# A change to a kernel

A Trainium2 kernel in raw Bass. Each change is traced through the code before it is run; then its result is given, and at the end why.

## The inputs

From the reference program:

~~~python
D_MODEL = 1024
BATCH = 1
SEQ = 256
DEPTH = 1
N_MEM = 256
D_MIX = D_MODEL
HEAD_DIM = 64
NSA_HEADS = 8
NSA_KV_HEADS = 2
NSA_WIDTH = NSA_HEADS * HEAD_DIM
NSA_KV_WIDTH = NSA_KV_HEADS * HEAD_DIM
CONV_WIDTH = D_MIX - NSA_WIDTH
CONV_K = 3
CMP_LEN = 32
CMP_STRIDE = 16
CMP_HIDDEN = 256
SEL_LEN = 64
N_SEL = 16
WINDOW = 512
Q_BLK = 128
ROPE_THETA = 10000.0
XATTN_HEADS = 4
XATTN_HEAD_DIM = D_MODEL // XATTN_HEADS
N_EXPERTS = 32
TOP_K = 4
D_FF = D_MODEL
SWIGLU_LIMIT = 7.0
SWIGLU_ALPHA = 1.702
MOE_BLK = 128
RMS_EPS = 1e-5
NEG_INF = -1e30
FORCED = 1e30
IN_SIZES = (NSA_WIDTH, NSA_KV_WIDTH, NSA_KV_WIDTH, NSA_KV_WIDTH, NSA_KV_WIDTH, NSA_KV_WIDTH, NSA_KV_WIDTH, 3 * NSA_HEADS, CONV_WIDTH, CONV_WIDTH, CONV_WIDTH)
IN_COLS = NSA_WIDTH + 6 * NSA_KV_WIDTH + 3 * NSA_HEADS + 3 * CONV_WIDTH
kernel_name = 'hymba_nsa_shortconv_moe_block'
~~~

The reference program's inputs, by name, type and shape:

~~~text
x: float32 [1, 256, 1024]
mem: float32 [1, 256, 1024]
positions: int32 [1, 256]
g_mix_norm: float32 [1, 1024]
w_mix_in: float32 [1, 1024, 2840]
cmp_pos_k: float32 [1, 32, 64]
cmp_pos_v: float32 [1, 32, 64]
cmp_w1_k: float32 [1, 2048, 256]
cmp_b1_k: float32 [1, 256]
cmp_w2_k: float32 [1, 256, 64]
cmp_w1_v: float32 [1, 2048, 256]
cmp_b1_v: float32 [1, 256]
cmp_w2_v: float32 [1, 256, 64]
conv_w: float32 [1, 3, 512]
g_nsa_out: float32 [1, 512]
g_conv_out: float32 [1, 512]
w_mix_out: float32 [1, 1024, 1024]
g_xattn_norm: float32 [1, 1024]
g_mem_norm: float32 [1, 1024]
w_xq: float32 [1, 1024, 1024]
w_xkv: float32 [1, 1024, 2048]
w_xo: float32 [1, 1024, 1024]
g_moe_norm: float32 [1, 1024]
w_router: float32 [1, 1024, 32]
b_router: float32 [1, 32]
w_gate_up: float32 [1, 32, 1024, 2048]
b_gate_up: float32 [1, 32, 2048]
w_down: float32 [1, 32, 1024, 1024]
b_down: float32 [1, 32, 1024]
g_final: float32 [1024]
~~~

## The kernel

This version passes the check below. Parts that the changes do not touch are left out, as marked.

~~~python
import math
import numpy as np
import concourse.bass as bass
from concourse import mybir
from contextlib import ExitStack
F32 = mybir.dt.float32
F32R = mybir.dt.float32r
BF16 = mybir.dt.bfloat16
I32 = mybir.dt.int32
ALU = mybir.AluOpType
ACT = mybir.ActivationFunctionType
AX = mybir.AxisListType.X
# ... lines 13 to 15 left out
S = 256
# ... lines 17 to 23 left out
CC = CONVW // P
# ... lines 25 to 27 left out
E = 32
FF = 1024
# ... lines 30 to 45 left out
    def link(ins, sem=None):
        sem = default if sem is None else sem
        key = id(sem)
        count[key] = count.get(key, 0) + 1
        ins.then_inc(sem, 1)
        eng.wait_ge(sem, count[key])
    return link
def trunk(nc, x, mem, positions, g_mix_norm, w_mix_in, cmp_pos_k, cmp_pos_v, cmp_w1_k, cmp_b1_k,
          cmp_w2_k, cmp_w1_v, cmp_b1_v, cmp_w2_v, conv_w, g_nsa_out, g_conv_out, w_mix_out,
          g_xattn_norm, g_mem_norm, w_xq, w_xkv, w_xo, g_moe_norm, w_router, b_router, w_gate_up,
          b_gate_up, w_down, b_down, g_final, inv_freq, out):
    ctx = ExitStack()
    with ctx:
        def sb(name, shape, dt=F32):
            return ctx.enter_context(nc.sbuf_tensor(name, shape, dt))
        def sem(name):
            return ctx.enter_context(nc.semaphore(name))
        with ExitStack() as early:
            def parts(name, shape):
                return early.enter_context(nc.sbuf_tensor(name, shape, F32R))
# ... lines 66 to 71 left out
        XM = sb("XM", [P, 4096])
        MK = sb("MK", [P, 2048 + SMALL])
        convT = sb("convT", [P, CC, S])
        A = sb("A", [P, 8192])
        H = sb("H", [P, T, D])
        XMT = sb("XMT", [P, 4096])
        QK = sb("QK", [P, 4096])
        for part, whole in ((QK_p, QK), (R_p, R), (XM_p, XM), (MK_p, MK), (convT_p, convT), (A_p, A), (H_p, H), (XMT_p, XMT)):
            assert nc.lookup_mloc(part).addr == nc.lookup_mloc(whole).addr
        XS_p, MV_p = XM_p[:, 0:2048], XM_p[:, 2048:4096]
        XS = XM[:, 0:2048].rearrange("p (t n) -> p t n", t=T)
        KT = XM[:, 2048:4096].rearrange("p (k n) -> p k n", k=KC)
# ... lines 84 to 86 left out
        xtf, mtf = XMT[:, 0:2048], XMT[:, 2048:4096]
        XT = xtf.rearrange("p (k n) -> p k n", k=KC)
        ROW_AT = [(R, R_p, kc * ROWC) for kc in range(6)] + [(R, R_p, 22528), (A, A_p, ROWB * ROWC)]
# ... lines 90 to 95 left out
        w_a = A[:, :].rearrange("p (k n) -> p k n", k=KC)
        w_c1 = A[:, :].rearrange("p (v m n) -> p v m n", v=2, m=MC)
        small = 2048
        def early_sb(shape, dt=F32):
            nonlocal small
            n = math.prod(shape[1:])
            flat = MK[0:shape[0], small:small + n]
# ... lines 103 to 106 left out
            if len(shape) == 3:
                return flat.rearrange("p (a b) -> p a b", a=shape[1])
            if len(shape) == 4:
                return flat.rearrange("p (a b c) -> p a b c", a=shape[1], b=shape[2])
# ... lines 111 to 125 left out
        QA, KA = QK[:, 0:2048], QK[:, 2048:4096]
# ... lines 127 to 148 left out
        xsf = XM[:, 0:2048]
# ... lines 150 to 153 left out
        def unit_raw(u):
            q, kc = u // KC, u % KC
            if u >= UNITS:
                return A, kc * D + (q - 7) * BANK
            if q < 3:
                return R, 10240 + kc * 3 * CONVW + (0, 2, 1)[q] * CONVW
            return (R if q < 5 else A), kc * D + ((q - 3) % 2) * BANK
        def raw(u):
# ... lines 162 to 177 left out
        cvw = convT[:].rearrange("p c n -> p (c n)")
# ... lines 179 to 181 left out
        conv_y = convT[:]
# ... lines 183 to 187 left out
        hx = early[:, 1280:1400]
        hy = early[:, 1400:1520]
        hTf = early[:, 1520:1640]
        hT = hTf.rearrange("p (c v n) -> p v c n", v=2, c=2)
        fold = early[:, 1640:1704].rearrange("p (v n) -> p v n", v=2)
        k_rows = A[:, 0:2048].rearrange("p (t n) -> p t n", t=T)
        Pb = tail[:, 0:2048].rearrange("p (b g k n) -> p b g k n", b=2, g=2, k=2)
        PTc = tail[:, 3072:3584]
        Pcf = tail[:, 3584:4096]
        Pc = Pcf.rearrange("p (a c) -> p a c", c=32)[:, :, 0:NCMP]
        PT = [tail[:, 4096 + 2048 * g:6144 + 2048 * g].rearrange("p (b j n) -> p b j n", b=4, j=J) for g in range(G)]
        gsr = early_sb([P, 4])
        gm_rows = early_sb([KC, P])
        wo_lo = R_p[:, 0:8192].rearrange("p (k n) -> p k n", k=KC)
        wo_hi = R_p[:, 8192:16384].rearrange("p (k n) -> p k n", k=KC)
        mix_hi = [XS_p[:, (1 - part) * 1024:(2 - part) * 1024].rearrange("p (c n) -> p c n", c=4) for part in range(2)]
        mix_lo = [R_p[:, 16384 + 2048:16384 + 3072].rearrange("p (c n) -> p c n", c=4),
                  convT_p[:, :].rearrange("p (c n) -> p c n", c=4)]
        MIX_BANKS = [[(6, 7), (4, 5)], [(6, 7), (0, 1)]]
        MIX_ORDER = [4, 5, 6, 7, 0, 1, 2, 3]
        MIX_AT = {4: [4, 5], 5: [6, 7], 6: [2, 3], 7: [0, 1]}
        U_FIRST = 2
        U_AT = {0: 6, 1: 3, 2: 5, 3: 4, 4: 4, 5: 4, 6: 4}
        U_AHEAD = 5
        KV_AFTER = {0: 0, 2: 2, 4: 4, 6: 6}
        assert U_FIRST + sum(U_AT.values()) == 4 * KC
        P2 = xsf.rearrange("p (t h n) -> p t h n", t=T, h=XH)
        qT2 = QA[:, :].rearrange("p (t c n) -> p t c n", t=T, c=KC)
        oT2 = mtf.rearrange("p (t c n) -> p t c n", t=T, c=KC)
        h_hi = XMT_p[:, 0:2048].rearrange("p (k n) -> p k n", k=KC)
        h_lo = XMT_p[:, 2048:4096].rearrange("p (k n) -> p k n", k=KC)
# ... lines 219 to 228 stand in the diff
        hT_b, selT_b, orow_b = sgm.rearrange("p (c n) -> p c n", c=4), gcl[:, 0:S], hmf
        junk = [A[:, 6144:7168], A[:, 6144:7168]]
        early_junk = convT[:].rearrange("p c n -> p (c n)")
        cvf = convT[:].rearrange("p c n -> p (c n)")
        xgT = cvf[:, 0:512].rearrange("p (m n) -> p m n", m=KC)
        selT = cvf[:, 512:768]
        selx = cvf[:, 768:896].rearrange("p (t n) -> p t n", t=T)
        ROW = ROUNDS * E
        keys = mkf[:, 0:T * ROW].rearrange("p (t c) -> p t c", t=T)
        gtab = mkf[:, 256:320].rearrange("p (t c) -> p t c", t=T)
        selg = mkf[:, 320:576].rearrange("p (t n) -> p t n", t=T)
        iot = mkf[:, 576:704]
        bdiff = cvf[0:96, 896:960]
        bsel = cvf[0:96, 960:992].bitcast(BF16)
        lead = cvf[0:96, 992:992 + E]
        rank = mkf[:, 1480:1480 + SLOTS]
        lg = mkf[:, 1552:1616].rearrange("p (t e) -> p t e", t=T)
        top = mkf[:, 1616:1632].rearrange("p (t e) -> p t e", t=T)
        gt = mkf[:, 1632:1696].rearrange("p (t e) -> p t e", t=T)
        eq = mkf[:, 1696:1760].rearrange("p (t e) -> p t e", t=T)
        cum = mkf[:, 1760:1824].rearrange("p (t e) -> p t e", t=T)
        need = mkf[:, 1824:1826]
        gex = mkf[:, 1826:1890].rearrange("p (t e) -> p t e", t=T)
        gsum = mkf[:, 1890:1892]
        gneg = mkf[:, 1892:1894]
        zer = mkf[:, 1894:1926]
        cmx = mkf[0:1, 704:705]
        token = mkf[0:1, 705:705 + SPARE + 1]
        koff = mkf[:, 2030:2030 + ROUNDS]
        flg = sb("flg", [1, ROUNDS], I32)
        tri = ra[:, 0:P]
        xg_rows = rb[0:4, 0:256]
        late = ring[9]
        gfin = late[:, 0:D]
        g_xgT = late[:, 1024:1536].rearrange("p (m n) -> p m n", m=KC)
        g_selx = late[:, 1536:1664].rearrange("p (t n) -> p t n", t=T)
        g_selg = late[:, 1664:1920].rearrange("p (t n) -> p t n", t=T)
        g_bsel = late[0:96, 1920:1952].bitcast(BF16)
        ps = ctx.enter_context(nc.psum_tensor("ps", [P, 8 * BANK], F32))
        def bank(i, n=1):
            return ps[:, i * BANK:(i + n) * BANK]
        G_BANK, U_BANK, O_BANK, X_BANK, Y_BANK = 0, 1, 2, 3, 4
        act_xhi, dve_xlo, act_rhi, dve_rlo, pe_rk, pe_xmT = (sem("act_xhi"), sem("dve_xlo"), sem("act_rhi"), sem("dve_rlo"),
                                                             sem("pe_rk"), sem("pe_xmT"))
        pe_unit, act_uhi, dve_ulo = sem("pe_unit"), sem("act_uhi"), sem("dve_ulo")
        act_cb, dve_u, pe_ubT, pe_kT = (sem("act_cb"), sem("dve_u"), sem("pe_ubT"),
                                                      sem("pe_kT"))
        ld_x, ld_mem, ld_prm, ld_misc, ld_pos = [sem(f"ld_x{i}") for i in range(T)], sem("ld_mem"), sem("ld_prm"), sem("ld_misc"), sem("ld_pos")
        ld_row = [sem(f"ld_row{i}") for i in range(5)]
# ... lines 278 to 289 stand in the diff
        pe_prm, dve_prm, dve_eps = sem("pe_prm"), sem("dve_prm"), sem("dve_eps")
        dve_rope = sem("dve_rope")
        act_rows = sem("act_rows")
        dve_rem, act_trig = sem("dve_rem"), sem("act_trig")
        dve_cnv, dve_kT = sem("dve_cnv"), sem("dve_kT")
        act_cy = sem("act_cy")
        act_whi, pool_wlo, act_thi, dve_tlo = sem("act_whi"), sem("pool_wlo"), sem("act_thi"), sem("dve_tlo")
        act_qkT = sem("act_qkT")
        pe_cT, dve_blk = sem("pe_cT"), sem("dve_blk")
        pe_hid, act_hid, dve_hx, act_hs, dve_hT = (sem("pe_hid"), sem("act_hid"),
                                                           sem("dve_hx"), sem("act_hs"), sem("dve_hT"))
        dve_ckv = sem("dve_ckv")
        dve_cx, act_ce, dve_cp = sem("dve_cx"), sem("act_ce"), sem("dve_cp")
        act_kv = sem("act_kv")
        pe_sc, dve_sx, act_e, dve_p, pe_pt, act_pt = (sem("pe_sc"), sem("dve_sx"), sem("act_e"), sem("dve_p"),
                                                     sem("pe_pt"), sem("act_pt"))
        dve_sm = sem("dve_sm")
        pe_pv, act_osq = sem("pe_pv"), sem("act_osq")
        pe_ss, act_sst, pe_mo, dve_h1 = sem("pe_ss"), sem("act_sst"), sem("pe_mo"), sem("dve_h1")
        pe_two, dve_two, act_two = sem("pe_two"), sem("dve_two"), sem("act_two")
        act_sp, dve_sp = sem("act_sp"), sem("dve_sp")
        act_rt, dve_rt = sem("act_rt"), sem("dve_rt")
        pe_s2, dve_m2, act_e2, dve_sum2 = sem("pe_s2"), sem("dve_m2"), sem("act_e2"), sem("dve_sum2")
        pe_xo, dve_h2 = sem("pe_xo"), sem("dve_h2")
        pe_lg, dve_ng, act_gx, dve_g, pe_cnt, dve_flg = (sem("pe_lg"), sem("dve_ng"), sem("act_gx"), sem("dve_g"),
                                                        sem("pe_cnt"), sem("dve_flg"))
        arrived = [sem(f"arrived{i}") for i in range(RING)]
        freed = sem("freed")
        m_selx, m_selg, m_bsel, m_gath, m_xg = sem("m_selx"), sem("m_selg"), sem("m_bsel"), sem("m_gath"), sem("m_xg")
        m_gcl, m_swi, m_sg, m_h = sem("m_gcl"), sem("m_swi"), sem("m_sg"), sem("m_h")
        m_tr, m_hT, m_sgT, m_sTc, m_bias, m_o = (sem("m_tr"), sem("m_hT"), sem("m_sgT"), sem("m_sTc"), sem("m_bias"),
                                                 sem("m_o"))
# ... lines 322 to 335 left out
        TWO = {x: n + 1 for n, x in enumerate([
            ("h1T", 0), ("h1T", 1), ("q", 0), ("qT", 0), ("q", 1), ("qT", 1), ("pT", 0), ("pv", 0),
            ("pT", 1), ("oT", 0), ("pv", 1), ("oT", 1), ("h2T", 0), ("h2T", 1), ("h2T", 2)])}
        EVICT = {x: n + 1 for n, x in enumerate(x for x in TWO if x[0] != "h1T")}
# ... lines 340 to 359 left out
        with nc.Block() as block:
            @block.sync
            def _(sp):
# ... lines 363 to 371 left out
                for r, v in rows:
                    n = v.shape[0] // P
# ... lines 374 to 380 left out
                for v, w in enumerate((cmp_pos_k, cmp_pos_v)):
# ... lines 382 to 391 left out
                for v, w in enumerate((cmp_w1_k, cmp_w1_v)):
# ... lines 393 to 395 left out
                sp.wait_ge(pe_unit, UNITS_V)
                nsa = w_mix_out[0, 0:NSA, :].rearrange("(g j d) n -> g j d n", g=G, j=J)
                for g in range(G):
                    for j in range(J):
                        sp.dma_start(w_out[g * HD:(g + 1) * HD, j, :], nsa[g, j]).then_inc(ld_out, 16)
                sp.dma_start(w_out[:, J:J + CC, :], chunked(w_mix_out[0, NSA:D, :])).then_inc(ld_out, 16)
                sp.wait_ge(pe_kT, 4)
                sp.dma_start(w_a, chunked(w_xq[0])).then_inc(ld_q2, 16)
                sp.wait_ge(pe_ss, 2)
                sp.wait_ge(pe_mo, 2 * T)
                for n in range(2):
                    sp.dma_start(w_o2[:, n], chunked(w_xo[0, :, n * BANK:(n + 1) * BANK])).then_inc(ld_o2, 16)
                def fill(e, j, slot):
                    if j < GU_FILLS:
                        src = w_gate_up[0, e, j * 2 * P:(j + 1) * 2 * P, :].rearrange("o (p c) n -> p (o c n)", c=2)
                    else:
                        f = (j - GU_FILLS) * 4 * P
                        src = w_down[0, e, f:f + 4 * P, :].rearrange("o (p c) n -> p (o c n)", c=4)
                    return sp.dma_start(ring[slot], src)
                for n, (k, j) in enumerate(STREAM):
                    if n == FILLS * A_EXP + 2:
                        sp.wait_ge(dve_flg, 1)
                        more = sp.value_load(flg[0:1, 1:2], min_val=0, max_val=1)
                        with sp.If(more > 0):
                            with sp.Fori(0, ROUNDS - 1) as r:
                                on = sp.value_load(flg[0:1, bass.ds(r + 1, 1)], min_val=0, max_val=1)
                                with sp.If(on > 0):
                                    with sp.Fori(0, E) as e:
                                        for i in range(FILLS):
                                            sp.wait_ge(g_freed, r * (E * FILLS) + e * FILLS + i + 1)
                                            fill(bass.ds(e, 1), i, spare_slot(i)).then_inc(g_arr[i % SPARE], 16)
# ... lines 427 to 443 stand in the diff
                        sp.wait_ge(pe_lg, T)
                    if n == 10:
                        sp.wait_ge(pe_cnt, T + 1)
                        sp.wait_ge(m_bsel, 1)
                    if n >= RING:
                        sp.wait_ge(freed, n - RING + 1)
                    if n == FILLS * E - 1:
                        f = (j - GU_FILLS) * 4 * P
                        halves = w_down[0, k:k + 1, f:f + 4 * P, :].rearrange("o (p h c) n -> p h (o c n)", h=2, c=2)
                        sp.dma_start(ring[ring_slot(k, j)][:, 0:2 * D], halves[:, 0]).then_inc(arrived[ring_slot(k, j)], 16)
                        sp.dma_start(ring[ring_slot(k, j)][:, 2 * D:4 * D], halves[:, 1]).then_inc(ld_last, 16)
                    else:
                        fill(slice(k, k + 1), j, ring_slot(k, j)).then_inc(arrived[ring_slot(k, j)], 16)
                sp.wait_ge(freed, FILLS * A_EXP + GU_FILLS + 2)
                sp.dma_start(gfin, g_final.rearrange("(a n) -> a n", a=1).to_broadcast([P, D])).then_inc(ld_end, 16)
                for i in range(2 * T):
                    t, cols = i // 2, slice(i % 2 * BANK, (i % 2 + 1) * BANK)
                    sp.wait_ge(f_out, i + 1)
                    sp.dma_start(out_v[:, t, cols], H[:, t, cols]).then_inc(st_out, 16)
                sp.wait_ge(st_out, 16 * 2 * T)
            @block.gpsimd
            def _(pool):
                link = links(pool, pool_seq)
                link(nc.gpsimd.memset(ident[:], 0.0))
                nc.gpsimd.affine_select(out=ident[:], in_=ident[:], compare_op=ALU.not_equal, fill=1.0, base=0,
                                        pattern=[[-1, P]], channel_multiplier=1).then_inc(pool_cst, 1)
                nc.gpsimd.memset(ones[:], 1.0).then_inc(pool_cst, 1)
                link(nc.gpsimd.memset(mask[:], 0.0))
                nc.gpsimd.affine_select(out=mask[:], in_=mask[:], compare_op=ALU.is_ge, fill=NEG, base=P,
                                        pattern=[[-1, S]], channel_multiplier=1).then_inc(pool_cst, 1)
                link(nc.gpsimd.memset(cmask[:], 0.0))
                nc.gpsimd.affine_select(out=cmask[:], in_=cmask[:], compare_op=ALU.is_ge, fill=NEG,
                                        base=-(CLEN - 1), pattern=[[P, T], [-CSTR, NCMP]],
                                        channel_multiplier=1).then_inc(pool_cst, 1)
                link(nc.gpsimd.memset(valid[:], 1.0))
                nc.gpsimd.affine_select(out=valid[:], in_=valid[:], compare_op=ALU.is_ge, fill=0.0,
                                        base=-(CLEN - 1), pattern=[[P, T]], channel_multiplier=1).then_inc(pool_cst, 1)
                def weight_low(i):
                    c = MIX_ORDER[i]
                    pool.wait_ge(act_whi, i + 1)
                    nc.gpsimd.tensor_tensor(wo_lo[:, c, :], w_out[:, c, :], wo_hi[:, c, :], ALU.subtract).then_inc(pool_wlo, 1)
                pool.wait_ge(pe_unit, UNITS_X)
                nc.gpsimd.memset(blkf, 0.0).then_inc(pool_cst, 1)
                nc.gpsimd.memset(Pcf, 0.0).then_inc(pool_cst, 1)
                i = 0
                for n in range(T * J):
# ... lines 490 to 499 stand in the diff
                for part in range(3):
                    link(nc.gpsimd.iota(bdiff[part * E:(part + 1) * E], pattern=[[0, SLOTS]], base=0, channel_multiplier=1,
                                        allow_small_or_imprecise_dtypes=True), pool_moe)
                link(nc.gpsimd.iota(lead, pattern=[[1, E]], base=0, channel_multiplier=0,
                                    allow_small_or_imprecise_dtypes=True), pool_moe)
                link(nc.gpsimd.memset(zer, 0.0), pool_moe)
                link(nc.gpsimd.iota(rank, pattern=[[1, SLOTS]], base=1, channel_multiplier=0,
                                    allow_small_or_imprecise_dtypes=True), pool_moe)
                link(nc.gpsimd.iota(koff, pattern=[[-SLOTS, ROUNDS]], base=-1, channel_multiplier=0,
                                    allow_small_or_imprecise_dtypes=True), pool_moe)
# ... lines 510 to 516 stand in the diff
                def root(t, src, junk):
                    link(nc.scalar.activation(junk, src, ACT.Square, accum_out=ss[:, t:t + 1]))
                    return nc.scalar.activation(rst[:, t:t + 1], ss[:, t:t + 1], ACT.Sqrt, bias=eps[:], scale=1.0 / D)
                act.dma_start(gm_rows[:], g_mix_norm[0].rearrange("(k n) -> k n", n=P)).then_inc(ld_gain, 16)
                act.wait_ge(dve_eps, 1)
                link(nc.scalar.activation(rst[:, 0:1], eps[:], ACT.Sqrt))
                def x_high(b):
                    if b == 0:
                        act.wait_ge(dve_prm, 1)
                    act.wait_ge(pe_xmT, b + 1)
                    for a in range(2):
                        c = 2 * b + a
                        nc.scalar.activation(x_hi[:, c, :], bank(3 + 4 * (b % 2))[:, a * S:(a + 1) * S], ACT.Copy,
                                             scale=gmx[:, c:c + 1]).then_inc(act_xhi, 1)
                def row_high(kc):
                    act.wait_ge(ld_row[ROW_GROUP[kc][0]], 16 * ROW_GROUP[kc][1])
                    if kc >= ROWB:
                        act.wait_ge(pe_rk, kc - ROWB + 1)
                    base, _, at = ROW_AT[kc]
                    for n, w in ((0, BANK), (1, BANK), (2, ROWC - 2 * BANK)):
                        nc.scalar.copy(row_hi[kc % ROWB][:, n * BANK:n * BANK + w], base[:, at + n * BANK:at + n * BANK + w]
                                       ).then_inc(act_rhi, 1)
                def unit_high(u):
                    q, kc = u // KC, u % KC
                    if q < 3:
                        act.wait_ge(ld_cnv[CNV_GROUP[kc][0]], 16 * CNV_GROUP[kc][1])
                    elif q < 5:
                        act.wait_ge(ld_xv, 16)
                    elif q < 7:
                        act.wait_ge(ld_xk, 16)
                    else:
                        act.wait_ge(ld_q2, 16)
# ... lines 549 to 551 left out
                    if u >= UNITS:
                        nc.scalar.activation(high(u), raw(u), ACT.Copy, scale=prm[:, R_XA + kc:R_XA + kc + 1]).then_inc(act_uhi, 1)
                    else:
                        nc.scalar.copy(high(u), raw(u)).then_inc(act_uhi, 1)
# ... lines 556 to 576 left out
                for v, w in enumerate((cmp_w2_k, cmp_w2_v)):
# ... lines 578 to 580 left out
                def rows_out(t):
                    pr = bank(4 * t, 3)
                    nc.scalar.copy(kraw[:, t], pr[:, NSA:NSA + 768].rearrange("p (k n) -> p k n", k=3)[:, :, 0:P]).then_inc(act_rows, 1)
# ... lines 584 to 631 left out
                nc.scalar.copy(qT[:, 0:2, :].rearrange("p a n -> p (a n)"), bank(0)).then_inc(act_qkT, 1)
                nc.scalar.copy(qT[:, 2:4, :].rearrange("p a n -> p (a n)"), bank(4)).then_inc(act_qkT, 1)
                nc.scalar.copy(kT.rearrange("p a n -> p (a n)"), bank(2)).then_inc(act_qkT, 1)
# ... lines 635 to 657 left out
                def pt_out(n):
# ... lines 659 to 662 left out
                    for g in range(G):
                        nb = 2 * (t + 1)
                        nc.scalar.copy(PT[g][:, 0:nb, j, :], bank(4 + g)[:, 0:nb * P].rearrange("p (b n) -> p b n", b=nb)
                                       ).then_inc(act_pt, 1)
                def hidden_out():
                    act.wait_ge(pe_hid, 1)
                    nc.scalar.copy(hid, bank(3)[:, 0:CHID]).then_inc(act_hid, 1)
# ... lines 670 to 675 left out
                def cmp_out():
                    act.wait_ge(pe_hid, 5)
                    nc.scalar.copy(PTc, bank(3)).then_inc(act_ce, 1)
                def weight_high(i):
# ... lines 680 to 685 left out
                    nc.scalar.copy(wo_hi[:, c, :], w_out[:, c, :]).then_inc(act_whi, 1)
# ... lines 687 to 738 left out
                def split_high(what, t, dst):
                    act.wait_ge(pe_two, TWO[what, t])
                    for h in range(2):
                        nc.scalar.copy(dst[:, 4 * h:4 * h + 4, :], bank(4 * t + h).rearrange("p (c n) -> p c n", c=4)).then_inc(act_sp, 1)
# ... lines 743 to 750 left out
                for u in range(UNITS + 4, UNITS + 8):
                    unit_high(u)
                for t in range(T):
                    act.wait_ge(dve_h1, T + t + 1)
                    root(t, H[:, t, :], sq_junk[t]).then_inc(act_rt, 1)
                    split_high("h1T", t, h_hi[:, :, t * P:(t + 1) * P])
                    for u in range(*((UNITS + 8, UNITS + 14), (UNITS + 14, UNITS + 16))[t]):
                        unit_high(u)
                link(nc.scalar.activation(smx[:, 0, 0:1], eps[:], ACT.Exp))
                act.wait_ge(dve_rt, 1)
                second("q", 0, 3, XS[:, 0, BANK:D], rst[:, 0:1])
                second("qT", 0, 1, last_half(qT2, 0))
                act.wait_ge(dve_rt, 2)
                second("q", 1, 7, XS[:, 1, BANK:D], rst[:, 1:2])
                def exps2(t):
                    act.wait_ge(dve_m2, t + 1)
                    act.wait_ge(pe_two, TWO["qT", t])
                    for h in range(XH):
                        nc.scalar.activation(P2[:, t, h, :], bank(4 * t + 2, 2)[:, h * S:(h + 1) * S], ACT.Exp,
                                             bias=cnm[:, XH * t + h:XH * t + h + 1], scale=XD ** -0.5,
                                             accum_out=csm[:, XH * t + h:XH * t + h + 1]).then_inc(act_e2, 1)
                second("qT", 1, 5, last_half(qT2, 1))
                def pv_second(t):
                    act.wait_ge(pe_two, TWO["pv", t])
                    act.wait_ge(dve_sum2, t + 1)
                    for h in (2, 3):
                        ins = nc.scalar.activation(XS[:, t, h * XD:(h + 1) * XD], bank(4 * t + 3)[:, (h - 2) * XD:(h - 1) * XD],
                                                   ACT.Copy, scale=csm[:, XH * t + h:XH * t + h + 1])
                    ins.then_inc(act_two, 1)
                exps2(0)
                second("pT", 0, 1, P2T[:, 0, 2:4].rearrange("p h m n -> p (h m n)"))
                exps2(1)
# ... lines 783 to 795 stand in the diff
                    root(t, H[:, t, :], junk[t]).then_inc(act_rt, 1)
                    if t == 0:
                        second_gain("h2T", t, R_MOE)
                for t in range(T):
                    act.wait_ge(dve_ng, t + 1)
                    nc.scalar.activation(gex[:, t, :], lg[:, t, :], ACT.Exp, bias=gneg[:, t:t + 1]).then_inc(act_gx, 1)
                act.wait_ge(m_gath, 1)
                nc.scalar.copy(hmf, bank(X_BANK)).then_inc(m_xr, 1)
                def expert(k):
                    act.wait_ge(m_gcl, k + 1)
                    nc.scalar.activation(sgm, gcl, ACT.Sigmoid, scale=ALPHA).then_inc(m_sg, 1)
                    if k + 1 < E:
                        act.wait_ge(m_gath, k + 2)
                        nc.scalar.copy(hmf, bank(X_BANK)).then_inc(m_xr, 1)
                    act.wait_ge(m_tr, k + 1)
                    nc.scalar.copy(hmf, bank(O_BANK)).then_inc(m_hT, 1)
                    act.wait_ge(freed, FILLS * (k + 1))
                    nc.scalar.copy(orow, bank(O_BANK)).then_inc(m_o, 1)
                for k in range(A_EXP):
                    expert(k)
                act.wait_ge(dve_flg, 1)
                more = act.value_load(flg[0:1, 1:2], min_val=0, max_val=1)
                with act.If(more > 0):
                    with act.Fori(0, ROUNDS - 1) as r:
                        on = act.value_load(flg[0:1, bass.ds(r + 1, 1)], min_val=0, max_val=1)
                        with act.If(on > 0):
                            with act.Fori(0, E) as e:
                                act.wait_ge(g_gath, r * (2 * E) + e * 2 + 1)
                                nc.scalar.copy(hmf, bank(X_BANK)).then_inc(g_sg, 1)
                                act.wait_ge(g_gcl, r * E + e + 1)
                                nc.scalar.activation(sgm, gcl, ACT.Sigmoid, scale=ALPHA).then_inc(g_sg, 1)
                                act.wait_ge(g_tr, r * E + e + 1)
                                nc.scalar.copy(hmf, bank(O_BANK)).then_inc(g_hT, 1)
                                act.wait_ge(g_freed, r * (E * FILLS) + e * FILLS + FILLS + SPARE)
                                nc.scalar.copy(orow, bank(O_BANK)).then_inc(g_o, 1)
# ... lines 831 to 833 left out
                nc.scalar.copy(hmf, bank(X_BANK)).then_inc(m_xr, 1)
                act.wait_ge(m_tr, A_EXP + 1)
                nc.scalar.copy(hmf, bank(O_BANK)).then_inc(m_hT, 1)
# ... lines 837 to 840 left out
                nc.scalar.copy(sgm, bank(X_BANK)).then_inc(m_hT, 1)
                act.wait_ge(freed, DN_A)
                nc.scalar.copy(orow, bank(O_BANK)).then_inc(m_o, 1)
                act.wait_ge(freed, FILLS * E)
                nc.scalar.copy(orow_b, bank(U_BANK)).then_inc(m_o, 1)
# ... lines 846 to 851 left out
            def _(dve):
# ... lines 853 to 857 left out
                def x_low(b, half=range(2)):
                    for a in half:
                        c = 2 * b + a
                        dve.wait_ge(act_xhi, 2 * b + 2)
                        V.scalar_tensor_tensor(x_lo[:, c, :], bank(3 + 4 * (b % 2))[:, a * S:(a + 1) * S], gmx[:, c:c + 1],
                                               x_hi[:, c, :], ALU.mult, ALU.subtract).then_inc(dve_xlo, 1)
                def row_low(kc, cols=range(3)):
                    base, part, at = ROW_AT[kc]
                    for n in cols:
                        w = min(BANK, ROWC - n * BANK)
                        dve.wait_ge(act_rhi, 3 * kc + n + 1)
                        V.tensor_tensor(part[:, at + n * BANK:at + n * BANK + w], base[:, at + n * BANK:at + n * BANK + w],
                                        row_hi[kc % ROWB][:, n * BANK:n * BANK + w], ALU.subtract).then_inc(dve_rlo, 1)
                def unit_low(u):
                    dve.wait_ge(act_uhi, u + 1)
                    if u >= UNITS:
                        V.scalar_tensor_tensor(low(u), raw(u), prm[:, R_XA + u % KC:R_XA + u % KC + 1], high(u),
                                               ALU.mult, ALU.subtract).then_inc(dve_ulo, 1)
                    else:
                        V.tensor_tensor(low(u), raw(u), high(u), ALU.subtract).then_inc(dve_ulo, 1)
# ... lines 878 to 895 left out
                link(V.tensor_scalar(turn[:], turn[:], big, None, ALU.subtract))
# ... lines 897 to 905 left out
                link(V.tensor_tensor(ang[:], ang[:], turn[:], ALU.subtract))
# ... lines 907 to 921 left out
                def rope(a1, a2, o1, o2, t, n, shape, sem_last):
                    sin, cos = trig[:, 0, t, :], trig[:, 1, t, :]
                    def bc(w):
                        return w.unsqueeze(1).unsqueeze(1).to_broadcast([P] + shape + [32])
                    def tmp(b):
                        return b[:, 0:n].rearrange("p (a b d) -> p a b d", a=shape[0], b=shape[1])
# ... lines 928 to 930 left out
                    link(V.tensor_tensor(o1, tmp(ra), tmp(rb), ALU.subtract))
# ... lines 932 to 948 left out
                def mem_low(b):
                    for a in range(2):
                        c = 2 * b + a
                        dve.wait_ge(act_xhi, KC + 2 * b + 2)
                        V.scalar_tensor_tensor(m_lo[:, c, :], bank((0, 4, 2, 6)[b])[:, a * S:(a + 1) * S],
                                               prm[:, R_MEM + c:R_MEM + c + 1], m_hi[:, c, :], ALU.mult, ALU.subtract
# ... lines 955 to 988 left out
                def conv_low():
                    dve.wait_ge(act_cy, CC + 1)
                    for c in range(CC):
                        dve.wait_ge(act_thi, c + 1)
                        V.scalar_tensor_tensor(mix_lo[1][:, c, :], conv_y[:, c, :], prm[:, R_CNV + c:R_CNV + c + 1],
                                               mix_hi[1][:, c, :], ALU.mult, ALU.subtract).then_inc(dve_tlo, 1)
# ... lines 995 to 1025 left out
                def cmp_scores():
# ... lines 1027 to 1035 left out
                    link(V.tensor_tensor(Pc, Pc, cnm[:].unsqueeze(2).to_broadcast([P, 16, NCMP]), ALU.subtract), dve_cx)
# ... lines 1037 to 1068 left out
                def o_low(t):
                    o = bank(7 if t == 0 else 3).rearrange("p (j n) -> p j n", j=J)
                    for j in range(J):
                        dve.wait_ge(act_thi, CC + J * t + J)
                        V.scalar_tensor_tensor(mix_lo[0][:, j, t * P:(t + 1) * P], o[:, j, :], prm[:, R_NSA + j:R_NSA + j + 1],
                                               mix_hi[0][:, j, t * P:(t + 1) * P], ALU.mult, ALU.subtract).then_inc(dve_tlo, 1)
# ... lines 1075 to 1151 left out
                def split_low(what, t, high, low):
                    for h in range(2):
                        dve.wait_ge(act_sp, SPLIT[what, t] + h + 1)
                        V.tensor_tensor(low[:, 4 * h:4 * h + 4, :], bank(4 * t + h).rearrange("p (c n) -> p c n", c=4),
                                        high[:, 4 * h:4 * h + 4, :], ALU.subtract).then_inc(dve_sp, 1)
# ... lines 1157 to 1203 left out
                def top_four(t):
# ... lines 1205 to 1210 left out
                    V.tensor_tensor_scan(cum[:, t, :], eq[:, t, :], zer, -4.0, ALU.add, ALU.add)
# ... lines 1212 to 1223 left out
                dve.wait_ge(pool_moe, 9)
# ... lines 1225 to 1347 left out
                dve.wait_ge(ld_end, 16)
# ... lines 1349 to 1356 left out
            def _(pe):
                mm = nc.tensor.matmul
                def tr(dst, src):
                    k = src.shape[0]
                    return nc.tensor.transpose(dst, src, ident[0:k, 0:k])
# ... lines 1362 to 1377 left out
                def rows(kc):
                    pe.wait_ge(dve_xlo, kc + 1)
                    _, part, at = ROW_AT[kc]
                    for n, w in ((0, BANK), (1, BANK), (2, ROWC - 2 * BANK)):
                        pe.wait_ge(dve_rlo, 3 * kc + n + 1)
                        for t in range(T):
                            tok = slice(t * P, (t + 1) * P)
                            last = split_mm(bank(4 * t + n)[:, 0:w], x_hi[:, kc, tok], x_lo[:, kc, tok],
                                            row_hi[kc % ROWB][:, n * BANK:n * BANK + w], part[:, at + n * BANK:at + n * BANK + w], kc)
# ... lines 1387 to 1389 left out
                pe.wait_ge(ld_gain, 16)
# ... lines 1391 to 1457 left out
                def cmp_transposes(b, src):
                    for g in range(G):
                        for t in range(T):
                            for i in range(2):
                                last = mm(bank(b)[i * HD:(i + 1) * HD, g * S + t * P:g * S + (t + 1) * P],
                                          src[:, t, 0, g * HD:(g + 1) * HD], ident[:], start=True, stop=True)
# ... lines 1464 to 1581 left out
                def mix_out(t, part, cols=(0, 1), chunks=range(4)):
                    high, low = mix_hi[part], mix_lo[part]
                    for n in cols:
                        for c in chunks:
                            for i, (a, w) in enumerate(((high, wo_hi), (high, wo_lo), (low, wo_hi))):
                                last = mm(bank(MIX_BANKS[part][t][n]), a[:, c, t * P:(t + 1) * P],
                                          w[:, 4 * part + c, n * BANK:(n + 1) * BANK],
# ... lines 1589 to 1665 left out
                def eight_transposes(what, t, src):
                    for c in range(KC):
                        last = tr(bank(4 * t + c // 4)[:, (c % 4) * P:(c % 4 + 1) * P], src[:, c * P:(c + 1) * P])
# ... lines 1669 to 1748 left out
                def four_transposes(n, src):
                    for c in range(4 * n, 4 * n + 4):
                        last = tr(bank(4 + n)[:, (c % 4) * P:(c % 4 + 1) * P], src[:, c * P:(c + 1) * P])
# ... lines 1752 to 1771 left out
                pe.wait_ge(pool_moe, 9)
# ... lines 1773 to 1791 left out
                def bias(b, at, which):
                    for s in range(2):
                        last = mm(bank(b)[s * SLOTS:(s + 1) * SLOTS, :], which, b_prt[:, at + s * BANK:at + (s + 1) * BANK],
                                  start=True, stop=False, skip_group_check=True)
                    return last
                def gate_up(j, xg, w):
                    for c in range(2):
                        for b, at in ((G_BANK, 0), (U_BANK, FF)):
                            for s in range(2):
                                last = mm(bank(b)[s * SLOTS:(s + 1) * SLOTS, :], xg[:, 4 * (j % 2) + 2 * c + j // 2, :],
                                          w[:, c * 2 * FF + at + s * BANK:c * 2 * FF + at + (s + 1) * BANK], start=False,
                                          stop=(j == 3 and c == 1), skip_group_check=True)
                    return last
                def down(i, w, o=O_BANK, h=hTm, part=range(4)):
                    for c in part:
                        for s in range(2):
                            last = mm(bank(o)[s * SLOTS:(s + 1) * SLOTS, :], h[:, c, i * SLOTS:(i + 1) * SLOTS],
                                      w[:, c * D + s * BANK:c * D + (s + 1) * BANK], start=False,
                                      stop=(i == 1 and c == 3), skip_group_check=True)
                    return last
                h_split = ucl.rearrange("p (n c) -> p c n", c=4)
                def h_transposes(b=O_BANK):
                    for c in range(4):
                        last = tr(bank(b)[:, c * P:(c + 1) * P], h_split[:, c, :])
                    return last
                def sel_transposes(sel):
                    for t in range(T):
                        last = tr(bank(G_BANK)[:, t * P:(t + 1) * P], sel[:, t, :])
                    return last
                def scatter(t, selT=selT, orow=orow):
                    for s in range(2):
                        last = mm(bank(Y_BANK + 2 * t + s), selT[s * SLOTS:(s + 1) * SLOTS, t * P:(t + 1) * P],
                                  orow[s * SLOTS:(s + 1) * SLOTS, :], start=False, stop=False, skip_group_check=True)
                    return last
                keep_warm(2)
                pe.wait_ge(m_selx, T)
# ... lines 1828 to 1834 stand in the diff
                        pe.wait_ge(m_sTc, k)
                    bias(G_BANK, 0, bsel)
                    pe.wait_ge(m_xg, k + 1)
                    bias(U_BANK, FF, bsel)
                    for j in range(GU_FILLS):
                        pe.wait_ge(arrived[ring_slot(k, j)], ring_at(k, j))
                        gate_up(j, xgT, ring[ring_slot(k, j)]).then_inc(freed, 1)
                    if k + 1 < E:
                        pe.wait_ge(m_selx, T * (k + 2))
                        gather(selx).then_inc(m_gath, 1)
                    if k == 0:
                        y_start(1)
                        pe.wait_ge(dve_flg, 1)
                    else:
                        pe.wait_ge(m_o, k)
                    if k >= 1:
                        pe.wait_ge(m_sTc, k)
                        scatter(0)
                        scatter(1).then_inc(m_y, 1)
                    if k + 1 < E:
                        pe.wait_ge(m_xr, k + 2)
                        pe.wait_ge(m_swi, 2 * k + 1)
                        gather_transposes().then_inc(m_xT, 1)
                    pe.wait_ge(m_h, k + 1)
                    h_transposes().then_inc(m_tr, 1)
                    pe.wait_ge(m_selg, T * (k + 1))
                    sel_transposes(selg).then_inc(m_sgT, 1)
                    pe.wait_ge(m_hT, k + 1)
                    bias(O_BANK, 2 * FF, bsel).then_inc(m_bias, 1)
                    for i in range(FILLS - GU_FILLS):
                        j = GU_FILLS + i
                        pe.wait_ge(arrived[ring_slot(k, j)], ring_at(k, j))
                        down(i, ring[ring_slot(k, j)]).then_inc(freed, 1)
# ... lines 1868 to 1874 left out
                with pe.If(more > 0):
                    with pe.Fori(0, ROUNDS - 1) as r:
                        on = pe.value_load(flg[0:1, bass.ds(r + 1, 1)], min_val=0, max_val=1)
                        with pe.If(on > 0):
                            with pe.Fori(0, E) as e:
# ... lines 1880 to 1885 left out
                                bias(U_BANK, FF, g_bsel)
                                pe.wait_ge(g_xg, r * E + e + 1)
                                for j in range(GU_FILLS):
                                    pe.wait_ge(g_arr[j % SPARE], r * (32 * E) + e * 32 + 16 * (j // SPARE + 1))
                                    gate_up(j, g_xgT, ring[spare_slot(j)]).then_inc(g_freed, 1)
# ... lines 1891 to 1894 left out
                                bias(O_BANK, 2 * FF, g_bsel)
                                for i in range(FILLS - GU_FILLS):
                                    j = GU_FILLS + i
                                    pe.wait_ge(g_arr[j % SPARE], r * (32 * E) + e * 32 + 16 * (j // SPARE + 1))
                                    down(i, ring[spare_slot(j)]).then_inc(g_freed, 1)
# ... lines 1900 to 1904 left out
                def gate_up_all(k):
# ... lines 1906 to 1909 left out
                    bias(U_BANK, FF, bsel)
                    for j in range(GU_FILLS):
                        pe.wait_ge(arrived[ring_slot(k, j)], ring_at(k, j))
                        gate_up(j, xgT, ring[ring_slot(k, j)]).then_inc(freed, 1)
                def down_ready(k, i):
                    j = GU_FILLS + i
                    pe.wait_ge(arrived[ring_slot(k, j)], ring_at(k, j))
                    return ring[ring_slot(k, j)]
# ... lines 1918 to 1928 left out
                bias(O_BANK, 2 * FF, bsel).then_inc(m_bias, 1)
# ... lines 1930 to 1935 left out
                bias(U_BANK, 2 * FF, bsel).then_inc(m_bias, 1)
# ... lines 1937 to 1950 left out
_INS = ['x', 'mem', 'positions', 'g_mix_norm', 'w_mix_in', 'cmp_pos_k', 'cmp_pos_v', 'cmp_w1_k', 'cmp_b1_k',
        'cmp_w2_k', 'cmp_w1_v', 'cmp_b1_v', 'cmp_w2_v', 'conv_w', 'g_nsa_out', 'g_conv_out', 'w_mix_out',
        'g_xattn_norm', 'g_mem_norm', 'w_xq', 'w_xkv', 'w_xo', 'g_moe_norm', 'w_router', 'b_router', 'w_gate_up',
        'b_gate_up', 'w_down', 'b_down', 'g_final']
def kernel(**inputs):
# ... lines 1956 to 1961 left out
    for name in _INS + ['inv_freq']:
        a = freq if name == 'inv_freq' else np.ascontiguousarray(inputs[name])
        arrays[f"in_{name}"] = a
        args.append(nc.dram_tensor(f"in_{name}", a.shape, mybir.dt.from_np(a.dtype), kind="ExternalInput").ap())
# ... lines 1966 to 1969 left out
~~~

## The check

Each version is built for the chip and then run in the instruction-level simulator with its race detector on. The run must end, and the outputs must be finite and agree with the reference within bounds. A version can fail by a data race, a semaphore race, a deadlock, NaN or inf, wrong values, a read of memory that it has not written, or a refusal by the build. The simulator fills memory that was never written with NaN and refuses most reads of bytes that still belong to an earlier tile. The race detector takes semaphore waits and drains, with what follows from them, as order. Queue order serves between TensorE's matmuls and transposes, except in the row-tile case below; on another engine it does not order a compute instruction's write after an earlier compute instruction's read, whatever the distance. It also counts as data races, when nothing orders them, two engines on one PSUM bank and 32-partition quadrant, reads included; two matmuls from different row tiles of one tiling mode into one bank and quadrant; and two Pool instructions in which different Q7 cores both read or both write the same 16 partitions, the cores being counted from each operand's start partition. A wait on an engine's compute instruction covers its earlier compute instructions. Most reads of SBUF or PSUM bytes last written under another tensor's name are refused, padding included.

## Change 1, to the kernel above

~~~diff
--- before.py
+++ after.py
@@ -219,10 +219,10 @@
         sq_junk = [QK[:, 2048 + t * D:2048 + (t + 1) * D] for t in range(T)]
         P2T = xtf.rearrange("p (t h m n) -> p t h m n", t=T, h=XH, m=2)
         R_slot = [R[:, f * 4096:(f + 1) * 4096] for f in range(6)]
-        ring = [R_slot[0], R_slot[2], R_slot[1], R_slot[3], QK[:, :], XM[:, :], R_slot[4], A[:, 0:4096], R_slot[5], XMT[:, :],
+        ring = [R_slot[0], R_slot[2], R_slot[1], R_slot[3], A[:, 0:4096], QK[:, :], XM[:, :], R_slot[4], R_slot[5], XMT[:, :],
                 MK[:, MOE_KEEP:MOE_KEEP + 4096]]
         BW = 2 * FF + D
-        b_raw = A[0:96, 0:BW]
+        b_raw = [A[0:96, 5632:5632 + 2 * FF], convT[0:96].rearrange("p c n -> p (c n)")]
         b_prt = A[0:96, 4096:4096 + BW // 2].bitcast(BF16)
         gcl, ucl, sgm, hmf, orow = (A[:, 5632 + 512 * i:6144 + 512 * i] for i in range(5))
         hTm = hmf.rearrange("p (c n) -> p c n", c=4)
@@ -278,12 +278,13 @@
         ld_cnv = [sem(f"ld_cnv{i}") for i in range(3)]
         ld_c1, ld_out, ld_xv, ld_xk, ld_q2, ld_o2 = (sem("ld_c1"), sem("ld_out"), sem("ld_xv"),
                                                             sem("ld_xk"), sem("ld_q2"), sem("ld_o2"))
-        ld_bias, ld_end, ld_gain = sem("ld_bias"), sem("ld_end"), sem("ld_gain")
+        ld_end, ld_gain = sem("ld_end"), sem("ld_gain")
+        ld_bias = [sem("ld_bias0"), sem("ld_bias1")]
         ld_last, g_done = sem("ld_last"), sem("g_done")
         pool_seq = sem("pool_seq")
         pool_cst = sem("pool_cst")
         pool_moe = sem("pool_moe")
-        act_part, pool_res = sem("act_part"), sem("pool_res")
+        pool_bias = sem("pool_bias")
         dve_seq, act_seq = sem("dve_seq"), sem("act_seq")
         act_sqrt = sem("act_sqrt")
         dve_rstd = sem("dve_rstd")
@@ -427,17 +428,15 @@
                             sp.wait_ge(g_done, 1)
                     if n == 2:
                         sp.wait_ge(pe_two, TWO["q", 1])
-                        for part in range(3):
-                            sp.dma_start(b_raw[part * E:(part + 1) * E, 0:2 * FF], b_gate_up[0]).then_inc(ld_bias, 16)
-                            sp.dma_start(b_raw[part * E:(part + 1) * E, 2 * FF:BW], b_down[0]).then_inc(ld_bias, 16)
-                    if n == 4:
+                        for i, src in enumerate((b_gate_up, b_down)):
+                            for part in range(3):
+                                sp.dma_start(b_raw[i][part * E:(part + 1) * E, :], src[0]).then_inc(ld_bias[i], 16)
+                    if n == 5:
                         sp.wait_ge(pe_s2, T)
-                    if n == 5:
+                    if n == 6:
                         sp.wait_ge(pe_two, TWO["oT", 1])
-                    if n == 6:
+                    if n == 7:
                         sp.wait_ge(pe_xo, 3)
-                    if n == 7:
-                        sp.wait_ge(act_part, 3)
                     if n == 8:
                         sp.wait_ge(pe_xo, 4)
                     if n == 9:
@@ -490,10 +489,17 @@
                     for _ in MIX_AT.get(n, []):
                         weight_low(i)
                         i += 1
-                def bias_rest(n):
-                    pool.wait_ge(act_part, 3 - n)
-                    link(nc.gpsimd.tensor_tensor(b_raw[0:n * E], b_raw[0:n * E], b_prt[0:n * E], ALU.subtract), pool_res)
-                bias_rest(2)
+                def bias_parts(i):
+                    raw = b_raw[i]
+                    prt = b_prt[:, 2 * FF * i:2 * FF * i + raw.shape[1]]
+                    pool.wait_ge(ld_bias[i], 16 * 3)
+                    link(nc.gpsimd.tensor_copy(prt, raw))
+                    for n in (2, 1):
+                        link(nc.gpsimd.tensor_tensor(raw[0:n * E], raw[0:n * E], prt[0:n * E], ALU.subtract))
+                        link(nc.gpsimd.tensor_copy(prt[0:n * E], raw[0:n * E]))
+                bias_parts(0)
+                bias_parts(1)
+                nc.gpsimd.memset(zer, 0.0).then_inc(pool_bias, 1)
                 pool.wait_ge(pe_two, TWO["pv", 1])
                 link(nc.gpsimd.iota(iot.rearrange("p (s n) -> p s n", s=2), pattern=[[0, 2], [1, SLOTS]], base=0,
                                     channel_multiplier=0, allow_small_or_imprecise_dtypes=True), pool_moe)
@@ -502,7 +508,6 @@
                                         allow_small_or_imprecise_dtypes=True), pool_moe)
                 link(nc.gpsimd.iota(lead, pattern=[[1, E]], base=0, channel_multiplier=0,
                                     allow_small_or_imprecise_dtypes=True), pool_moe)
-                link(nc.gpsimd.memset(zer, 0.0), pool_moe)
                 link(nc.gpsimd.iota(rank, pattern=[[1, SLOTS]], base=1, channel_multiplier=0,
                                     allow_small_or_imprecise_dtypes=True), pool_moe)
                 link(nc.gpsimd.iota(koff, pattern=[[-SLOTS, ROUNDS]], base=-1, channel_multiplier=0,
@@ -510,7 +515,6 @@
                 link(nc.gpsimd.memset(tri, 0.0))
                 link(nc.gpsimd.affine_select(out=tri, in_=tri, compare_op=ALU.is_ge, fill=1.0, base=0,
                                              pattern=[[-1, P]], channel_multiplier=1), pool_moe)
-                bias_rest(1)
             @block.scalar
             def _(act):
                 link = links(act, act_seq)
@@ -783,13 +787,9 @@
                 pv_second(0)
                 second("pT", 1, 5, P2T[:, 1, 2:4].rearrange("p h m n -> p (h m n)"))
                 second("oT", 0, 1, last_half(oT2, 0))
-                act.wait_ge(ld_bias, 16 * 6)
-                nc.scalar.copy(b_prt, b_raw).then_inc(act_part, 1)
                 pv_second(1)
                 second("oT", 1, 5, last_half(oT2, 1))
-                for n in (2, 1):
-                    act.wait_ge(pool_res, 3 - n)
-                    nc.scalar.copy(b_prt[0:n * E], b_raw[0:n * E]).then_inc(act_part, 1)
+                act.wait_ge(pool_bias, 1)
                 for t in range(T):
                     act.wait_ge(dve_h2, 2 * t + 2)
                     act.wait_ge(pe_two, TWO["oT", t])
@@ -1828,7 +1828,7 @@
                 gather(selx).then_inc(m_gath, 1)
                 pe.wait_ge(m_xr, 1)
                 gather_transposes().then_inc(m_xT, 1)
-                pe.wait_ge(act_part, 3)
+                pe.wait_ge(pool_bias, 1)
                 def expert(k):
                     pe.wait_ge(m_bsel, k + 1)
                     if k >= 1:
~~~

### Trace

1. Hunks in order.
- Hunk 1: `ring[4]` becomes `A[:, 0:4096]`. QK, XM and `R_slot[4]` move to slots 5, 6 and 7. `b_raw` becomes a pair, A columns 5632 to 7680 and all of convT, both on 96 partitions.
- Hunk 2: `ld_bias` becomes two semaphores. `act_part` and `pool_res` go, and `pool_bias` comes.
- Hunk 3: six bias DMAs at n == 2 go to the two buffers. The waits at n == 4 to 7 are shifted.
- Hunk 4: `bias_rest(2)` is replaced by `bias_parts(0)`, `bias_parts(1)` and a memset of `zer` that increments `pool_bias`.
- Hunk 5: `link(nc.gpsimd.memset(zer, 0.0), pool_moe)` is removed.
- Hunk 6: `bias_rest(1)` is removed.
- Hunk 7: ACT loses its bias copies and waits `pool_bias` >= 1.
- Hunk 8: PE waits `pool_bias` >= 1 in place of `act_part` >= 3.

2. Does each fill after the ring change still follow the last use of its bytes? SP runs in order. At n == 2 it waits `sp.wait_ge(pe_two, TWO["q", 1])`, so the fill of A 0:4096 at n == 4 comes after the q projection of both tiles, which reads `w_a`. The bias bytes no longer sit there: `b_raw[0]` starts at 5632 and `b_prt` spans 4096 to 4096 + 3072 // 2 = 5632. QK at n == 5 has `pe_s2`, XM at n == 6 has `oT` 1, `R_slot[4]` at n == 7 has `pe_xo` 3, and `R_slot[5]` at n == 8 has `pe_xo` 4. Each wait moved with its buffer. `late = ring[9]` is still XMT.

3. Are the bias shapes right? `2 * FF` is 2048, so `b_raw[0]` is [96, 2048] at 5632:7680. convT is [P, CC, S] with CC = 512 / 128 = 4, which gives [96, 1024], the size of `b_down`. `prt` for i = 0 is columns 0:2048 of the bf16 view, and for i = 1 it is 2048:3072. BW is 3072, so both fit exactly.

4. Does the three-part split keep its values? Rows 0:32, 32:64 and 64:96 all hold the same raw value. The first copy rounds all 96 rows to bf16. For n = 2, rows 0:64 become raw minus rounded, and the copy gives their second part. For n = 1, rows 0:32 become the remainder. Three distinct parts result, as before. Every operand starts at partition 0, is in SBUF, and each step is linked on `pool_seq`. The Trainium skill's GPSIMD page says consecutive Pool instructions are no barrier between Q7 cores; the waits inside `link` answer that, and no operand crosses cores here.

5. Do the DMA counts agree? Each `ld_bias[i]` receives three DMAs of 16, and Pool waits `16 * 3` = 48. The full total is awaited, so a partial arrival cannot meet it.

6. Is A 5632:7680 overwritten too early? `junk` is A 6144:7168, written by ACT's `root` for H after the attention. ACT now waits `act.wait_ge(pool_bias, 1)` before that loop. The increment is on the memset after both linked `bias_parts`, so Pool has finished with the raw bytes. The scratch tiles `gcl` to `orow` belong to the later expert phase.

7. Can `pool_bias` itself be part of a cycle? Pool needs `ld_bias`, SP needs `q` 1, and `q` 1 precedes ACT's new wait in ACT's order: `second("q", 1, ...)` stands well before it. No cycle appears. The PE wait is later still.

8. Is the earlier memset of `zer` safe? It used to follow `pool.wait_ge(pe_two, TWO["pv", 1])` and now precedes it. `zer` is `mkf[:, 1894:1926]`. The definition of `mkf` and what the attention reads from MK are in lines left out. If the memory's V lies there, an unordered Pool write against PE reads is possible. The printed lines do not decide this, so it stays a risk.

9. The removed memset also carried an increment. What did `pool_moe` reach before? Counting Pool's links that name it: `iot` gives 1. The loop `for part in range(3)` over `bdiff` brings it to 4, `lead` to 5, `zer` to 6, `rank` to 7 and `koff` to 8. The `affine_select` on `tri` brings it to 9. The memset of `tri` links on the default `pool_seq` and does not count.

10. What does it reach after? `iot` 1, `bdiff` 2 to 4, `lead` 5, `rank` 6, `koff` 7, `tri` 8. The moved `zer` now does `.then_inc(pool_bias, 1)`. After `tri` the gpsimd block ends, because `@block.scalar` follows at once. The Fori bodies of the overflow rounds are on other engines. So the total is 8.

11. Were the waits on it changed? The kernel prints `dve.wait_ge(pool_moe, 9)` and `pe.wait_ge(pool_moe, 9)`, and neither stands in a hunk. Could another engine supply the ninth? `link` makes Pool wait for its own count 1, 2, 3 and so on after each increment, and in the passing version Pool alone brings it to exactly 9. No printed line elsewhere increments it. DVE therefore stops at 8 < 9, and PE cannot pass its own wait either.

12. What follows from the stop? DVE's wait stands ahead of its expert-phase work, so `m_selx` is never raised. ACT waits `dve_ng`, and SP waits on `freed` and then `f_out`. Nothing else can raise `pool_moe`, and Pool's stream has ended. The wait is unmet on every schedule.

13. Is anything else left behind by the removed names? `act_part` and `pool_res` appear in no printed line after the change, and SP's n == 7 wait on `act_part` is gone. The ACT copies and their waits are gone together.

14. Weighing: the bias split, the ring order and the new semaphores hold. The early `zer` write is a possible race whose deciding lines are unseen. The missing ninth increment is certain from the printed lines. The forecast is that the run hangs with DVE waiting for `pool_moe` >= 9 while it stays at 8.

Verdict before the run: it deadlocks (chance of passing: 3 in 100).

### Result

The version failed with a data race.

~~~text
RaceCondition: Single-core race (core 0)
WRITE(MK) without proper synchronization with prior op READ(MK) which is PE instruction #1039, but this WRITE is only synchronized with PE instructions through #975.
Prior Instruction I-4322 :  PE Matmult out=[dt.float32@ps_set+3840:[[4096, 128], [1, 256]]] in=[dt.float32@MK_set+1792:[[4808, 128], [1, 256]], dt.float32@XMT_set+1920:[[4096, 128], [1, 128]]] start_tensor_calc=False stop_tensor_calc=True tile_size=(128, 128) tile_position=(0, 0)  update:S[pe_two]++1
Current Instruction I-672 :  PL Memset wait:S[pool_seq]>=14 out=[dt.float32@MK_set+1894:[[4808, 128], [1, 32]]] mode=Const constant=0  update:S[pool_bias]++1
~~~

## Trying a fix

Step 8 found it: Pool I-672 writes MK 1894:1926 inside PE #1039's read 1792:2048, ordered only through #975. Steps 9 to 12 hold too. `zer` must return behind `pv` 1 as a `pool_moe` link, while `pool_bias` moves to the final bias copy, where both tensors' Pool work has already ended.

~~~diff
--- before.py
+++ after.py
@@ -497,8 +497,7 @@
                     for n in (2, 1):
                         link(nc.gpsimd.tensor_tensor(raw[0:n * E], raw[0:n * E], prt[0:n * E], ALU.subtract))
-                        link(nc.gpsimd.tensor_copy(prt[0:n * E], raw[0:n * E]))
+                        link(nc.gpsimd.tensor_copy(prt[0:n * E], raw[0:n * E]), pool_bias if (i, n) == (1, 1) else None)
                 bias_parts(0)
                 bias_parts(1)
-                nc.gpsimd.memset(zer, 0.0).then_inc(pool_bias, 1)
                 pool.wait_ge(pe_two, TWO["pv", 1])
                 link(nc.gpsimd.iota(iot.rearrange("p (s n) -> p s n", s=2), pattern=[[0, 2], [1, SLOTS]], base=0,
@@ -509,4 +508,5 @@
                 link(nc.gpsimd.iota(lead, pattern=[[1, E]], base=0, channel_multiplier=0,
                                     allow_small_or_imprecise_dtypes=True), pool_moe)
+                link(nc.gpsimd.memset(zer, 0.0), pool_moe)
                 link(nc.gpsimd.iota(rank, pattern=[[1, SLOTS]], base=1, channel_multiplier=0,
                                     allow_small_or_imprecise_dtypes=True), pool_moe)
~~~

The memset again follows Pool's wait for `pv` 1, and `pool_moe` reaches 9 for DVE and PE. `pool_bias` rises exactly once, on the last linked copy, so the waits of ACT and PE for 1 still cover both bias tensors. No buffer is added. The remaining risk is a left-out use of convT or A that meets the early bias loads or the new ring order; the printed waits make that unlikely. Chance of passing: 86 in 100.

The patched version passed the check.

The run confirms that the patched order and counts pass; it was not run on a chip. The patch cures the race and gives up only the early write of `zer`. No run tested the `pool_moe` repair alone. "Steps 9 to 12 hold too" is too wide: step 12 has SP waiting on `freed`, but at n == 10 it already waits for `pe_cnt` and `m_bsel`. No other printed place needs mending.

## Why change 1 failed

The rule that decides is the check's: a write must be ordered, by semaphore waits or drains and what follows from them, after an earlier read of the same bytes by another engine. The Trainium skill's architecture page agrees that engines run independently unless a semaphore joins them.

Before the change, `pool.wait_ge(pe_two, TWO["pv", 1])` stood ahead of the memset and supplied that order. The wait for `ld_bias` reaches back only to `TWO["q", 1]`, which is too early for the reads of the attention.

A chip is exposed too: the zeros can land before the matmul reads those columns. How often was not run.

The trace in hindsight. Step 14 went wrong: it ranked the missing increment first because it is "certain". Step 8 had the real fault but left it at "The printed lines do not decide this". The base of `mkf` is indeed unprinted, but the printed order told much: in the passing kernel Pool writes `iot`, `zer`, `rank` and `koff`, all in `mkf`, after the wait for `("pv", 1)`. Of these the change moved `zer` alone ahead of it. The detector raises at the memset, before the later waits can stall for good.

Steps 9 to 11 recount correctly: 9 before, 8 after, against two waits for 9. That hang is a second fault, masked by the race and not run; the patched version restores the ninth increment.

To carry over. When a write is moved ahead of a wait on its own queue, check which reads and writes of those bytes that wait covered, and recount the semaphore its old increment fed. Where a race and a hang are both present, the run reports the one that it meets first.
